# A change to a kernel

A Trainium2 kernel in raw Bass. Each change is traced through the code before it is run; then its result is given, and at the end why.

## The inputs

From the reference program:

~~~python
D_MODEL = 2048
BATCH = 1
SEQ = 128
DEPTH = 1
DEC_BATCH = 1
DEC_SEQ = 512
PAST_LEN = 256
GRID_W = 64
N_HEADS = 16
N_KV_HEADS = 4
HEAD_DIM = 128
Q_GROUP = N_HEADS // N_KV_HEADS
ATTN_WIDTH = N_HEADS * HEAD_DIM
KV_WIDTH = N_KV_HEADS * HEAD_DIM
WINDOW = 128
BLOCK = 128
CONV_WIDTH = D_MODEL // 2
CONV_KERNEL = 31
N_EXPERTS = 16
D_EXPERT = D_MODEL // 2
EC_FACTOR = 2
ROPE_BASE = 10000.0
EPS = 1e-6
N_MOD = 6
NEG = -1e30
SPLITS = (2 * CONV_WIDTH,
          2 * CONV_WIDTH + ATTN_WIDTH,
          2 * CONV_WIDTH + ATTN_WIDTH + KV_WIDTH,
          2 * CONV_WIDTH + ATTN_WIDTH + 2 * KV_WIDTH,
          2 * CONV_WIDTH + ATTN_WIDTH + 2 * KV_WIDTH + D_MODEL)
IN_COLS = 2 * CONV_WIDTH + ATTN_WIDTH + 2 * KV_WIDTH + 2 * D_MODEL
kernel_name = "hybrid_diffusion_conformer_swa_ec_step"
_drawn_inputs = setup_inputs
def setup_inputs(seed: int = 0) -> dict:
    key = jax.random.key(seed)
    ks = jax.random.split(key, 32)
    f32 = jnp.float32
    nrm = lambda k, shp, s: jax.random.normal(k, shp, f32) * s
    D = D_MODEL
    return {
        "x_prompt": nrm(ks[0], (BATCH, SEQ, D), 1.0),
        "x_sample": nrm(ks[1], (DEC_BATCH, DEC_SEQ, D), 1.0),
        "c": nrm(ks[2], (DEC_BATCH, D), 1.0),
        "cache_k": nrm(ks[3], (DEC_BATCH, DEPTH, PAST_LEN, N_KV_HEADS, HEAD_DIM), 1.0),
        "cache_v": nrm(ks[4], (DEC_BATCH, DEPTH, PAST_LEN, N_KV_HEADS, HEAD_DIM), 1.0),
        "c_ctx": nrm(ks[5], (D,), 1.0),
        "w_ada": nrm(ks[6], (DEPTH, D, N_MOD * D), 0.5 * D ** -0.5),
        "b_ada": nrm(ks[7], (DEPTH, N_MOD * D), 0.01),
        "norm1_g": 1.0 + nrm(ks[8], (DEPTH, D), 0.01),
        "w_in": nrm(ks[9], (DEPTH, D, IN_COLS), D ** -0.5),
        "conv_dw": nrm(ks[10], (DEPTH, CONV_KERNEL, CONV_WIDTH), CONV_KERNEL ** -0.5),
        "conv_dw_b": nrm(ks[11], (DEPTH, CONV_WIDTH), 0.01),
        "conv_ln_g": 1.0 + nrm(ks[12], (DEPTH, CONV_WIDTH), 0.01),
        "conv_ln_b": nrm(ks[13], (DEPTH, CONV_WIDTH), 0.01),
        "w_conv_out": nrm(ks[14], (DEPTH, CONV_WIDTH, D), CONV_WIDTH ** -0.5),
        "attn_sink": nrm(ks[15], (DEPTH, N_HEADS), 0.5),
        "w_attn_out": nrm(ks[16], (DEPTH, ATTN_WIDTH, D), ATTN_WIDTH ** -0.5),
        "w_out": nrm(ks[17], (DEPTH, D, D), D ** -0.5),
        "norm2_g": 1.0 + nrm(ks[18], (DEPTH, D), 0.01),
        "w_router": nrm(ks[19], (DEPTH, D, N_EXPERTS), D ** -0.5),
        "b_router": nrm(ks[20], (DEPTH, N_EXPERTS), 0.01),
        "w_exp_gate": nrm(ks[21], (DEPTH, N_EXPERTS, D, D_EXPERT), D ** -0.5),
        "w_exp_up": nrm(ks[22], (DEPTH, N_EXPERTS, D, D_EXPERT), D ** -0.5),
        "w_exp_down": nrm(ks[23], (DEPTH, N_EXPERTS, D_EXPERT, D), D_EXPERT ** -0.5),
        "final_norm_g": 1.0 + nrm(ks[24], (D,), 0.01),
    }
def setup_inputs(seed=0):
    import zlib
    import numpy as np
    out = dict(_drawn_inputs(seed))
    spreads = {}
    factors = {'cache_k': 6.151,
     'cache_v': 5.115,
     'b_ada': 4.327,
     'norm1_g': 5.971,
     'conv_dw_b': 8.0,
     'conv_ln_g': 8.0,
     'conv_ln_b': 8.0,
     'attn_sink': 8.0,
     'norm2_g': 8.0,
     'b_router': 8.0,
     'final_norm_g': 5.661}
    for name, (base, spread) in spreads.items():
        noise = np.random.default_rng([zlib.crc32(name.encode()), seed]).standard_normal(out[name].shape)
        drawn = base * np.exp(spread * noise) if base else spread * noise
        out[name] = __import__('jax').numpy.asarray(drawn.astype(out[name].dtype))
    for name, factor in factors.items():
        out[name] = (out[name] * factor).astype(out[name].dtype)
    return out
~~~

## The kernel

This version passes the check below. Parts that the changes do not touch are left out, as marked.

~~~python
import concourse.bass as bass
from concourse import mybir
from concourse.alu_op_type import AluOpType as ALU
F32 = mybir.dt.float32
F32R = mybir.dt.float32r
ACT = mybir.ActivationFunctionType
AX = mybir.AxisListType.X
ds = bass.ds
D = 2048
KT = D // 128
NL = 512
NC = 128
N = NL + NC
PAST = 256
NH, NKV, HD = 16, 4, 128
GROUP = NH // NKV
CW = D // 2
CT = CW // 128
TAPS = 31
PAD = TAPS // 2
NE = 16
FT = (D // 2) // 128
CAPL, CAPC = 2 * NL // NE, 2 * NC // NE
CAP = CAPL + CAPC
EPS = 1e-6
SCALE = HD ** -0.5
NEG = -1e30
HALF = N // 2
ZW = PAD + NL + 2 * PAD + NC + PAD
CO = ZW - 2 * PAD
UNIT = 2048
RAW, SPL = 4, 2
A1, QN, GN, SN, TN, CN, ON = 2 * KT, 24, 16, 32, 16, 8, 16
ADA = 6 * KT
U = 4
US = 8
G_Q = A1
G_G = G_Q + QN
G_S = G_G + GN
G_T = G_S + 3 * SN
G_C = G_T + TN
G_O = G_C + CN
G_E = G_O + ON
CREDIT = SPL
SLOTS = 2 * CAP
LAT0 = (0, SLOTS - CAPL)
CTX0 = (CAPL, CAP)
AHEAD = 3
PHASES = (KT, KT, FT, FT)
PIECES = sum(PHASES)
BODIES = NE // 4
BODY_PIECES, BODY_SCATTERS, BODY_INNERS = 4 * PIECES, 4 * 2 * KT, 4 * 2
OLD_ITEMS = 7
BODY_TURNS = 2 * (4 + KT // 2 + 4)
class Step:
    def __init__(self):
        self.pair = self.piece = self.scatter = self.turn = self.turned = self.slots_done = self.inner = self.outer = 0
        self.what = None
    def now(self, *what):
        self.what = what
        return self
def raw_use(first, stride, body, i, k):
    at = first + stride * k
    return at % RAW, at // RAW + i * (body * stride // RAW)
def build(nc, a, out):
    def sem(name):
        return nc.alloc_semaphore(name)
    base = 16512
    X0 = base
# ... lines 70 to 74 left out
    def at(name, shape, dtype, offset):
        offset = (offset + 31) // 32 * 32
        names[name] = nc.alloc_sbuf_tensor_at(name, shape, dtype, offset=offset)
        size = 4
        for x in shape[1:]:
            size *= x
        assert offset + size <= Z0, (name, offset + size)
        return names[name], offset + size
    hhi, o = at("hhi", [128, KT, N], F32R, X0)
    hlo, o = at("hlo", [128, KT, N], F32R, o)
    raw, o = at("raw", [128, RAW, UNIT], F32, R0)
# ... lines 86 to 88 left out
    SMALL = o
    mod, o = at("mod", [128, ADA, 2], F32, o)
    bada, o = at("bada", [128, ADA], F32, o)
    cond, o = at("cond", [128, KT, 2], F32, o)
# ... lines 93 to 99 left out
    ident, o = at("ident", [128, 128], F32, o)
    ones, o = at("ones", [128, 128], F32, o)
    mx, o = at("mx", [128, 2], F32, o)
    nm, o = at("nm", [128, 1], F32, o)
    dn, o = at("dn", [128, 3], F32, o)
    rd, o = at("rd", [128, 2], F32, o)
    brt, o = at("brt", [16, 1], F32, o)
    gates, o = at("gates", [128, 4], F32, o)
    xin, o = at("xin", [128, KT, N], F32, Y0)
    t1, o = at("t1", [128, N], F32, o)
    t2, o = at("t2", [128, N], F32, o)
    t3, o = at("t3", [128, N], F32, o)
    t4, o = at("t4", [128, N], F32, o)
    rstd, o = at("rstd", [128, N], F32, o)
    assert o <= SMALL
    zt, o = at("zt", [128, CT, ZW], F32, Y0)
    ctmp, o = at("ctmp", [128, CO], F32, o)
    ktg, o = at("ktg", [128, N + PAST], F32, o)
    vg, o = at("vg", [128, (N + PAST) // 128, HD], F32, o)
    qh, o = at("qh", [128, 2, N], F32, o)
    sm, o = at("sm", [128, 384], F32, o)
    pe_, o = at("pexp", [128, 640], F32, o)
    pn, o = at("pn", [128, 640], F32, o)
    pt_sb, o = at("pt_sb", [128, 640], F32, o)
    ao, o = at("ao", [128, 2, 128], F32, o)
    th, o = at("th", [128, 2, N], F32, o)
    mask, o = at("mask", [128, 384], F32, o)
    assert o <= SMALL, (o, SMALL)
    cost, o = at("cost", [128, N], F32, Y0)
    sint, o = at("sint", [128, N], F32, o)
    ra, o = at("ra", [128, N], F32, o)
    rb, o = at("rb", [128, N], F32, o)
    rbs, o = at("rbs", [128, N], F32, o)
    ro, o = at("ro", [128, N], F32, o)
# ... lines 134 to 138 left out
    ahi, o = at("ahi", [128, CT, N], F32R, Y0 + CT * ZW * 4)
    gl, o = at("gl", [128, 2, N], F32, o)
    att4, _ = at("att4", [128, 4, N], F32, o - 2 * N * 4)
    mo, o = at("mo", [128, 2, N], F32, o)
    lt1, o = at("lt1", [128, N], F32, o)
    lt2, o = at("lt2", [128, N], F32, o)
    assert o <= SMALL, (o, SMALL)
    ls1, _ = at("ls1", [128, 672], F32, Y0 + CT * ZW * 4)
    ls2, _ = at("ls2", [128, 672], F32, Y0 + CT * ZW * 4 + 2688)
    ls3, _ = at("ls3", [128, 672], F32, Y0 + CT * ZW * 4 + 2 * 2688)
    lq, _ = at("lq", [128, 2, 672], F32, Y0 + CT * ZW * 4 + 3 * 2688)
    xr, o = at("xr", [128, KT, N], F32, Y0)
    YE = o
    sq, o = at("sq", [128, N], F32, YE)
    ssum, o = at("ssum", [128, N], F32, o)
    e1, o = at("e1", [128, N], F32, o)
    e2, o = at("e2", [128, N], F32, o)
    e3, o = at("e3", [128, N], F32, o)
    h2t, o = at("h2t", [128, 1, N], F32, o)
    assert o <= SMALL, (o, SMALL)
    h2, o = at("h2", [128, 5, D], F32, X0)
    xhi, o = at("xhi", [128, 2, KT, SLOTS], F32R, o)
    xlo, o = at("xlo", [128, 2, KT, SLOTS], F32R, o)
    assert o <= R0
    ehi, o = at("ehi", [128, AHEAD, 1024], F32R, S0)
    elo, o = at("elo", [128, AHEAD, 1024], F32R, o)
    hthi, o = at("hthi", [128, FT, 128], F32R, o)
    zeros, _ = at("zeros", [128, 1024], F32, o)
# ... lines 167 to 172 left out
    PW = o
    wr, _ = at("wr", [128, KT, NE], F32, S0)
# ... lines 175 to 188 left out
    pu = nc.alloc_psum_tensor("pu", [128, 4, 512], F32)
    ps = nc.alloc_psum_tensor("ps", [128, 2, 512], F32)
    pt = nc.alloc_psum_tensor("pt", [128, 2, 512], F32)
    def dr(name, shape):
        return nc.dram_tensor(name, shape, F32).ap()
# ... lines 194 to 197 left out
    mx_d = dr("mixed_a", [KT, 128, N])
    raw_loaded = [sem(f"raw_loaded{i}") for i in range(RAW)]
    raw_freed = [sem(f"raw_freed{i}") for i in range(RAW)]
    hi_ready, lo_ready = sem("hi_ready"), sem("lo_ready")
    dense_mm = sem("dense_mm")
    psum_free = [sem("psum_free0"), sem("psum_free1")]
    ada_read = sem("ada_read")
    small_loaded = sem("small_loaded")
    x_loaded = [sem(f"x_loaded{i}") for i in range(4)]
    const_made = sem("const_made")
    cond_ready = sem("cond_ready")
    sq_made, sq_summed = sem("sq_made"), sem("sq_summed")
    norm_mm, norm_t, norm_sq = sem("norm_mm"), sem("norm_t"), sem("norm_sqrt")
    vec_done = sem("vec_done")
# ... lines 212 to 251 left out
    SEGS = [(0, 0, 0, HALF), (HALF, 1, 0, NL - HALF), (NL, 1, NL - HALF, HALF)]
    def att_steps():
        return [(h, j) for h in range(GROUP) for j in range(NL // 128 + 1)]
    STEPS = att_steps()
    NS = len(STEPS)
    CUT = [NS * k // US for k in range(US + 1)]
# ... lines 258 to 261 left out
        at_ = Step()
# ... lines 263 to 298 left out
    def keys_of(j):
        lo, hi = max(0, j - 1), min(NL // 128, j + 2)
        return lo, hi
    def sync_program(sp):
        def load(src, slot, use, first=False):
            if not first:
                sp.wait_ge(raw_freed[slot], 2 * use)
            sp.dma_start(raw[:, slot, :], src).then_inc(raw_loaded[slot], 16)
        for k in range(RAW):
            load(a["w_ada"][k], k, 0, first=True)
# ... lines 309 to 329 left out
    def pool_program(pool):
        def settle():
            pool.sem_inc(pool_passed, 1)
        pool.memset(ident[:, :], 0.0).then_inc(const_made, 1)
        pool.memset(ones[:, :], 1.0 / D).then_inc(const_made, 1)
        pool.wait_ge(const_made, 2)
        pool.affine_select(out=ident[:, :], in_=ident[:, :], compare_op=ALU.not_equal, fill=1.0, base=0,
                           pattern=[[-1, 128]], channel_multiplier=1).then_inc(const_made, 1)
        for dst, name in ((cond, "cond"), (bada, "b_ada"), (norms, "norms"), (taps, "taps"), (convp, "convp"),
                          (sinks, "sinks")):
            pool.dma_start(dst[:], a[name]).then_inc(small_loaded, 16)
        pool.dma_start(brt[:, :], a["b_router"]).then_inc(small_loaded, 16)
        for c in range(4):
            pool.dma_start(xin[:, 4 * c:4 * c + 4, :], a["x"][:, 4 * c:4 * c + 4, :]).then_inc(x_loaded[c], 16)
# ... lines 344 to 347 left out
        def store_v(n):
            pool.wait_ge(v_read, n + 1)
            pool.dma_start(out["v"][n], vst[:, NL:N]).then_inc(vx_stored, 16)
            pool.wait_ge(v_tok, n + 1)
            pool.dma_start(v_d[n], vtk[:, :].rearrange("p (t d) -> p t d", d=HD)).then_inc(v_stored, 16)
        def rotate(n, dst, state=None):
            pool.wait_ge(rope_b, n + 1)
            settle()
            for q in range(4):
                s = q ^ 1
                pool.dma_start(rbs[32 * q:32 * q + 32, :], rb[32 * s:32 * s + 32, :]).then_inc(rope_swapped, 16)
            pool.wait_ge(rope_out, n + 1)
            settle()
            pool.dma_start(dst, ro[:, :]).then_inc(rope_stored, 16)
            if state is not None:
                pool.dma_start(state, ro[:, NL:N]).then_inc(rope_stored, 16)
# ... lines 364 to 369 left out
        def load_group(i):
            pool.wait_ge(rope_stored, 16 * (2 * NKV + NH))
            pool.wait_ge(v_stored, 16 * NKV)
            pool.wait_ge(att_pv, NS * i)
            settle()
            pool.dma_start(ktg[:, 0:N], kT_d[i]).then_inc(kv_loaded, 16)
            pool.dma_start(ktg[:, N:N + PAST], a["cache_k"][i]).then_inc(kv_loaded, 16)
            pool.dma_start(vg[:, 0:5, :], v_d[i]).then_inc(kv_loaded, 16)
            pool.dma_start(vg[:, 5:7, :], a["cache_v"][i]).then_inc(kv_loaded, 16)
        def load_q(i, h):
            pool.wait_ge(att_qk, NS * i + 5 * h + 5)
            settle()
            pool.dma_start(qh[:, h % 2, :], qT_d[i * GROUP + h]).then_inc(q_loaded[h % 2], 16)
# ... lines 383 to 401 left out
        def gate_load(m, which):
            pool.dma_start(gl[:, m % 2, :], th_d[which * KT + m]).then_inc(gl_loaded[m % 2], 16)
# ... lines 404 to 430 left out
        with pool.Fori(0, KT) as m:
            pool.wait_ge(fin_y, m + 1)
            settle()
            pool.dma_start(out["y"][m], xr[:, ds(m, 1), :].rearrange("p a n -> p (a n)")).then_inc(fin_stored, 16)
        pool.wait_ge(fin_stored, 16 * KT)
        pool.wait_ge(vx_stored, 16 * NKV)
        pool.wait_ge(rope_stored, 16 * (2 * NKV + NH))
    def norm_chain(vec, act_side, step, total, mean, t, r, w1, w2, width):
        n = total
        def did(ins):
            nonlocal n
            ins.then_inc(step, 1)
            n += 1
            vec.wait_ge(step, n)
# ... lines 445 to 447 left out
        did(nc.vector.tensor_tensor(w2, r, r, ALU.mult))
        did(nc.vector.tensor_tensor(w2, w2, t, ALU.mult))
        did(nc.vector.tensor_scalar(w2, w2, -0.5, 1.5, ALU.mult, ALU.add))
        did(nc.vector.tensor_tensor(r, r, w2, ALU.mult))
        return n
    def tensor_program(pe):
        def ada_unit(slot, use, read, bank):
            pe.wait_ge(raw_loaded[slot], 16 * (use + 1))
            pe.wait_ge(ada_read, read)
            for kt in range(KT):
                last = nc.tensor.matmul(bank[:, 0:2], raw[:, slot, kt * 128:kt * 128 + 128], cond[:, kt, :],
                                        start=kt == 0, stop=kt == KT - 1)
            last.then_inc(raw_freed[slot], 2)
        def dense(d, p, dk, pk, hi, lo, k0, k1, off, kts):
            for kt in range(k0, k1):
                w = off + kt * 128
                for c in range(2):
                    o = pu[:, 2 * pk + c, 0:HALF]
                    cols = slice(c * HALF, c * HALF + HALF)
                    nc.tensor.matmul(o, whi[:, dk, w:w + 128], hi[:, kt, cols], start=kt == 0, stop=False)
                    nc.tensor.matmul(o, whi[:, dk, w:w + 128], lo[:, kt, cols], start=False, stop=False)
                    last = nc.tensor.matmul(o, wlo[:, dk, w:w + 128], hi[:, kt, cols], start=False,
                                            stop=kt == kts - 1)
            if k1 == kts:
                last.then_inc(dense_mm, 1)
        def dense_start(d, p, i=0, body=0):
            pe.wait_ge(hi_ready, d + 1)
            pe.wait_ge(lo_ready, d + 1)
            pe.wait_ge(psum_free[p % 2], i * (body // 2) + (p // 2 + 1))
        def mean_over_channels(src, dst, width, signal):
            for c in range(2):
                last = nc.tensor.matmul(dst[:, c, 0:width], ones[:, :], src[:, c * width:(c + 1) * width],
                                        start=True, stop=True)
            last.then_inc(signal, 1)
        pe.sem_inc(dense_mm, CREDIT)
        pe.sem_inc(att_qk, 10)
        pe.wait_ge(const_made, 3)
        pe.wait_ge(cond_ready, 1)
        with pe.Fori(0, A1 // RAW) as i:
            for k in range(RAW):
                ada_unit(*raw_use(0, 1, RAW, i, k), i * RAW + k + 1, pu[:, k, :])
        pe.wait_ge(sq_summed, KT)
        pe.wait_ge(ada_read, RAW + A1)
        mean_over_channels(t1, pu, HALF, norm_mm)
        pe.wait_ge(h_hi, KT)
        pe.wait_ge(h_lo, KT)
        for d in range(2 * NKV):
            dense_start(d, d)
            dense(d, d, d % 2, d % 2, hhi, hlo, 0, KT, 0, KT)
            if 1 <= d <= NKV:
# ... lines 498 to 527 left out
        def turn(i, n):
            h, j = STEPS[n]
            lo, hi = keys_of(j)
            blocks = hi - lo + 2 if j < 4 else 1
            pe.wait_ge(att_pn, i * NS + (n + 1))
            pe.wait_ge(att_out, i * NS + n)
            for b in range(blocks):
                last = nc.tensor.transpose(pt[:, 0, 128 * b:128 * b + 128] if b < 4 else ps[:, 1, 0:128],
                                           pn[:, 128 * b:128 * b + 128], ident[:, :])
            last.then_inc(att_tr, 1)
        def pv(i, n):
            h, j = STEPS[n]
            lo, hi = keys_of(j)
            vs = [*range(lo, hi), 5, 6] if j < 4 else [4]
            pe.wait_ge(att_pt, i * NS + (n + 1))
            for b, v in enumerate(vs):
                last = nc.tensor.matmul(pt[:, 0, 0:128], vg[:, v, :], pt_sb[:, 128 * b:128 * b + 128],
                                        start=b == 0, stop=b == len(vs) - 1)
            last.then_inc(att_pv, 1)
        with pe.Fori(0, SN // US) as i:
            for k in range(US):
# ... lines 549 to 552 left out
                for x, n in enumerate(steps):
                    qk(i, n)
                    dense(d, d, k % 2, k % 2, hhi, hlo, cuts[x], cuts[x + 1], 0, KT)
                    turn(i, n)
                    if x < 2:
                        at_ = G_S + 3 * k + 1 + x
                        ada_unit(at_ % RAW, at_ // RAW + i * (3 * US // RAW),
                                 i * (2 * US) + (RAW + A1 + 2 * k + x), pt[:, 1, :])
                    pv(i, n)
        D_T = QN + GN + SN
        for t in range(TN):
            d = D_T + t
            dense_start(d, d)
            for kt in range(KT):
                if t == 0:
                    pe.wait_ge(attn_hi, kt + 1)
# ... lines 569 to 594 left out
        for kt in range(KT):
# ... lines 596 to 625 left out
        last.then_inc(rt_pe, 1)
        def gather(g, ready, bank, u):
            pe.wait_ge(sel_made, ready)
            pe.wait_ge(psu_lo, u + 1)
            for kt in (2 * g, 2 * g + 1):
                o = ps[:, bank, SLOTS * (kt % 2):SLOTS * (kt % 2) + SLOTS]
                for t in range(5):
                    last = nc.tensor.matmul(o, h2[:, t, kt * 128:kt * 128 + 128], oh[:, t, :], start=t == 0,
                                            stop=t == 4)
            last.then_inc(psu_mm, 1)
        def scatter(m, c, x, y_count, s):
            if k_first(m, c):
                pe.wait_ge(y_lo, y_count)
            pe.wait_ge(sc_add, s + 1)
            cols = slice(128 * (m % 8), 128 * (m % 8) + 128)
            toks = slice(HALF * c, HALF * c + HALF)
            nc.tensor.matmul(pt[:, c, 0:HALF], yhi[:, cols], oht[:, x, toks], start=True, stop=False)
            nc.tensor.matmul(pt[:, c, 0:HALF], ylo[:, cols], oht[:, x, toks], start=False,
                             stop=True).then_inc(sc_mm, 1)
        def k_first(m, c):
            return m % 8 == 0 and c == 0
# ... lines 647 to 697 left out
    RV_LOGITS = 5
    RV_AFF = 5
    RV_MASK = RV_AFF + 2 + 2 * (CAPL // 8) + 2 * (CAPC // 8) + 1
    RV_MK5 = RV_MASK + 1
    RV_END = RV_MK5 + 1
# ... lines 703 to 707 left out
    def scalar_program(act):
        def split_hi(slot, use, d, dk):
            act.wait_ge(raw_loaded[slot], 16 * (use + 1))
            act.wait_ge(dense_mm, d_done(d))
            nc.scalar.copy(whi[:, dk, :], raw[:, slot, :]).then_inc(hi_ready, 1)
            act.wait_ge(hi_ready, d + 1)
            act.sem_inc(raw_freed[slot], 1)
        def ada_read_out(slot, use, n, bank):
            act.wait_ge(raw_freed[slot], 2 * use + 2)
            act.wait_ge(small_loaded, 16 * 7)
            nc.scalar.activation(mod[:, ds(n, 1), :].rearrange("p a c -> p (a c)"), bank[:, 0:2], ACT.Identity,
                                 bias=bada[:, ds(n, 1)]).then_inc(ada_read, 1)
        act.sem_inc(ada_read, RAW)
        act.wait_ge(small_loaded, 16 * 7)
        nc.scalar.activation(cond[:, :, :], cond[:, :, :], ACT.Silu).then_inc(cond_ready, 1)
        for kt in range(KT):
            act.wait_ge(x_loaded[kt // 4], 16)
            if kt >= 2:
                act.wait_ge(sq_summed, kt - 1)
            nc.scalar.activation((t2 if kt % 2 else t3)[:, :], xin[:, kt, :], ACT.Square).then_inc(sq_made, 1)
        with act.Fori(0, A1 // RAW) as i:
            for k in range(RAW):
                ada_read_out(*raw_use(0, 1, RAW, i, k), i * RAW + k, pu[:, k, :])
        act.wait_ge(norm_t, 2)
        nc.scalar.activation(rstd[:, :], t2[:, :], ACT.Sqrt).then_inc(norm_sq, 1)
        act.wait_ge(gsc_ready, 1)
        for kt in range(KT):
            act.wait_ge(xn_ready, kt + 1)
            nc.scalar.activation(hhi[:, kt, 0:NL], xin[:, kt, 0:NL], ACT.Identity, scale=gsc[:, kt, 0:1],
                                 bias=mod[:, kt, 0:1])
            nc.scalar.activation(hhi[:, kt, NL:N], xin[:, kt, NL:N], ACT.Identity, scale=gsc[:, kt, 1:2],
                                 bias=mod[:, kt, 1:2]).then_inc(h_hi, 1)
        def ahead(i, k, body, first, stride, d0, count, nxt):
            if isinstance(i, int) and i * body + k + 2 >= count:
                if nxt is None:
                    return None
                m = i * body + k + 2 - count
                return (*raw_use(nxt, 1, U, 0, m), d0 + count + m)
            return (*raw_use(first, stride, body, i, k + 2), i * body + (d0 + k + 2))
# ... lines 747 to 750 left out
        for d in range(2 * NKV):
            if d < NKV:
# ... lines 753 to 756 left out
                nc.scalar.copy(vst[:, :].rearrange("p (c n) -> p c n", c=2),
                               pu[:, 2 * (d % 2):2 * (d % 2) + 2, 0:HALF]).then_inc(v_read, 1)
                act.wait_ge(v_read, d + 1)
                act.sem_inc(psum_free[d % 2], 1)
            if 1 <= d <= NKV:
                n = d - 1
                act.wait_ge(v_tr, n + 1)
                if n:
                    act.wait_ge(v_stored, 16 * n)
                nc.scalar.copy(vtk[:, 0:640], pt[:, :, :].rearrange("p b n -> p (b n)")[:, 0:640]).then_inc(v_tok, 1)
            split_hi(*raw_use(G_Q, 1, U, 0, d + 2), d + 2, d % 2)
        with act.Fori(2 * NKV // U, QN // U) as i:
# ... lines 769 to 771 left out
        def glu(i, k):
            n = i * U + k
            if k % 2 == 0:
                act.wait_ge(dense_mm, n + (QN + 1 + CREDIT))
                act.wait_ge(glu_z, i * (U // 2) + k // 2)
                nc.scalar.activation(gsig[:, :].rearrange("p (c n) -> p c n", c=2),
                                     pu[:, 2 * (k % 2):2 * (k % 2) + 2, 0:HALF], ACT.Sigmoid).then_inc(glu_sig, 1)
                act.wait_ge(glu_sig, i * (U // 2) + k // 2 + 1)
                act.sem_inc(psum_free[0], 1)
# ... lines 781 to 791 left out
        def softmax(i, n):
# ... lines 793 to 803 left out
            else:
                nc.scalar.activation(pe_[:, 0:NC], ps[:, 0, 0:NC], ACT.Exp, bias=nm[:, 0:1], scale=SCALE,
                                     accum_out=dn[:, 0:1])
                nc.scalar.activation(dn[:, 1:2], sinks[:, head], ACT.Exp, bias=nm[:, 0:1]).then_inc(att_exp, 1)
        def turned(i, n):
            h, j = STEPS[n]
            lo, hi = keys_of(j)
            w = 128 * (hi - lo + 2) if j < 4 else 128
            act.wait_ge(att_tr, i * NS + (n + 1))
            last = nc.scalar.copy(pt_sb[:, 0:min(w, 512)], pt[:, 0, 0:min(w, 512)])
            if w > 512:
                last = nc.scalar.copy(pt_sb[:, 512:w], ps[:, 1, 0:w - 512])
            last.then_inc(att_pt, 1)
        def head_out(i, n):
            act.wait_ge(att_pv, i * NS + (n + 1))
            if n >= 2:
                act.wait_ge(att_stored[n % 2], (i * (NS // 2) + n // 2) * 16)
            else:
                act.wait_ge(att_stored[n % 2], (i * (NS // 2)) * 16)
            nc.scalar.copy(ao[:, n % 2, :], pt[:, 0, 0:128]).then_inc(att_out, 1)
        def stage_s(i):
            for k in range(US):
                steps = list(range(CUT[k], CUT[k + 1]))
                for x, n in enumerate(steps):
                    softmax(i, n)
                    turned(i, n)
                    if x < 2:
                        at_ = G_S + 3 * k + 1 + x
                        ada_read_out(at_ % RAW, at_ // RAW + i * (3 * US // RAW), i * (2 * US) + (A1 + 2 * k + x),
                                     pt[:, 1, :])
                    head_out(i, n)
                act.wait_ge(dense_mm, i * US + (QN + GN + k + 1 + CREDIT))
                act.wait_ge(th_stored[k % 2], (i * (US // 2) + k // 2) * 16)
                nc.scalar.activation(th[:, k % 2, :].rearrange("p (c n) -> p c n", c=2),
                                     pu[:, 2 * (k % 2):2 * (k % 2) + 2, 0:HALF], ACT.Tanh,
                                     scale=0.5).then_inc(th_ready, 1)
                act.wait_ge(th_ready, i * US + (k + 1))
                act.sem_inc(psum_free[k % 2], 1)
                slot, use, d2 = ahead(i, k, US, G_S, 3, QN + GN, SN, G_T)
                split_hi(slot, use, d2, k % 2)
        with act.Fori(0, SN // US - 1) as i:
            stage_s(i)
        stage_s(SN // US - 1)
        D_T = QN + GN + SN
        act.wait_ge(dense_mm, D_T + CREDIT)
        for m in range(KT):
            act.wait_ge(attn_loaded[m % 4], 16 * (m // 4 + 1))
            nc.scalar.copy(hhi[:, m, :], att4[:, m % 4, :]).then_inc(attn_hi, 1)
        def ln_squares():
            for m in range(CT):
                act.wait_ge(ln_c, 1 + m + 1)
                if m >= 2:
                    act.wait_ge(ln_sum2, m - 1)
                nc.scalar.activation(lq[:, m % 2, 0:CO], zt[:, m, 0:CO], ACT.Square).then_inc(ln_sq, 1)
        def ln_root():
            act.wait_ge(ln_c, LN_R)
            nc.scalar.activation(ls2[:, 0:CO], ls3[:, 0:CO], ACT.Sqrt).then_inc(norm_sq, 1)
        def ln_swish():
            act.wait_ge(ln_c, LN_RSTD)
            for m in range(CT):
# ... lines 864 to 872 left out
                if m == 0:
                    act.wait_ge(ln_c, LN_RSTD + CT)
                nc.scalar.copy(ahi[:, m, :], row[:, 0:N]).then_inc(ln_hi, 1)
        def finish_split(t, base_d, first, n_next, n):
            if t + 2 < n:
                split_hi(*raw_use(first, 1, U, 0, t + 2), base_d + t + 2, t % 2)
            elif n_next is not None:
                split_hi(*raw_use(n_next, 1, U, 0, t + 2 - n), base_d + t + 2, t % 2)
# ... lines 881 to 889 left out
        for m in range(KT):
            act.wait_ge(mix_sum, m + 1)
            nc.scalar.copy(hhi[:, m, :], (lt2 if m % 2 else lt1)[:, 0:N]).then_inc(mix_hi, 1)
            if m % 2:
                c = m // 2
# ... lines 895 to 903 left out
        for kt in range(KT):
# ... lines 905 to 910 left out
            nc.scalar.activation(h2t[:, 0, NL:N], row[:, NL:N], ACT.Identity, scale=gsc[:, kt, 1:2],
                                 bias=mod[:, 3 * KT + kt, 1:2]).then_inc(h2_act, 1)
            if kt >= 1:
                turned_hi(kt - 1)
        turned_hi(KT - 1)
        act.wait_ge(h2_tr, KT)
        nc.scalar.activation(lgT[:, :], ps[0:16, :, :].rearrange("p b n -> p (b n)")[:, 0:N], ACT.Identity,
                             bias=brt[:, 0:1]).then_inc(rt_act, 1)
        act.wait_ge(rt_vec, 2)
        nc.scalar.activation(sm5[:, :, :], sm5[:, :, :], ACT.Exp).then_inc(rt_act, 1)
        act.wait_ge(rt_vec, RV_END)
        def piece_hi(i, slot):
            unit, use = raw_use(G_E, 1, BODY_PIECES // 2, i, slot // 2)
            act.wait_ge(raw_loaded[unit], 16 * (use + 1))
            cols = slice(1024 * (slot % 2), 1024 * (slot % 2) + 1024)
            nc.scalar.copy(ehi[:, slot % 3, :], raw[:, unit, cols]).then_inc(ex_hi, 1)
        def gather_hi(g, buf, bank, u):
            act.wait_ge(psu_mm, u + 1)
            v = ps[:, bank, 0:2 * SLOTS].rearrange("p (k s) -> p k s", k=2)
            nc.scalar.copy(xhi[:, buf, 2 * g:2 * g + 2, :], v).then_inc(psu_hi, 1)
        def outer_hi(x, h, pieces, scattered, turned):
            act.wait_ge(ex_mm, pieces)
            act.wait_ge(sc_mm, scattered)
            act.wait_ge(psu_lo, turned + 2)
            nc.scalar.activation(yhi[:, :].rearrange("p (c n) -> p c n", c=2), pu[:, 2 * h:2 * h + 2, :],
                                 ACT.Identity, scale=gates[:, x:x + 1]).then_inc(y_hi, 1)
        for n in range(AHEAD):
            piece_hi(0, n)
        for g in range(KT // 2):
            gather_hi(g, 0, g % 2, g)
        def experts(i, last_body):
            for st in body_steps():
# ... lines 943 to 947 left out
                elif kind == "slots":
                    act.wait_ge(psu_mm, i * BODY_TURNS + (KT // 2 + st.turn + 1))
                    if h == 0:
                        nc.scalar.copy(oht[:, x, 0:256], ps[:, st.turn % 2, 0:256]).then_inc(psu_hi, 1)
                    else:
                        nc.scalar.copy(oht[:, x, NL:N], ps[:, st.turn % 2, 0:NC]).then_inc(psu_hi, 1)
                elif kind == "gather":
                    gather_hi(k, (st.pair + 1) % 2, st.turn % 2, i * BODY_TURNS + (KT // 2 + st.turn))
# ... lines 956 to 959 left out
                elif kind == "inner":
                    act.wait_ge(ex_mm, i * BODY_PIECES + st.piece)
                    nc.scalar.activation(hid[:, :], pu[:, 2 * h, :], ACT.Silu).then_inc(hid_silu, 1)
                elif kind == "outer":
                    outer_hi(x, h, i * BODY_PIECES + st.piece, i * BODY_SCATTERS + st.scatter,
# ... lines 965 to 969 left out
        for kt in range(KT):
# ... lines 971 to 976 left out
    def d_done(d):
        D_C = QN + GN + SN + TN
        if isinstance(d, int):
            prev = d - SPL
            if prev < D_C:
                return prev + 1 + CREDIT
            if prev < D_C + CN:
                return D_C + 2 * (prev - D_C + 1) + CREDIT
            return prev + CN + 1 + CREDIT
        return d + (1 + CREDIT - SPL)
    LN_R = 1 + CT + 2
    LN_RSTD = LN_R + 4
    ln_sum2 = sem("ln_sum2")
    def turned_hi(kt):
        nc.scalar.wait_ge(h2_tr, kt + 1)
        nc.scalar.copy(h2[:, :, kt * 128:kt * 128 + 128],
                       pu[:, 2 * (kt % 2):2 * (kt % 2) + 2, :].rearrange("p b n -> p (b n)")[:, 0:640]
                       .rearrange("p (t c) -> p t c", c=128)).then_inc(h2_hi, 1)
    def vector_program(vec):
        chain = [0]
        def link(ins):
            chain[0] += 1
            ins.then_inc(vec_done, 1)
            vec.wait_ge(vec_done, chain[0])
        def split_lo(slot, use, d, dk):
            vec.wait_ge(hi_ready, d + 1)
            nc.vector.tensor_tensor(wlo[:, dk, :], raw[:, slot, :], whi[:, dk, :].bitcast(F32),
                                    ALU.subtract).then_inc(lo_ready, 1)
            vec.wait_ge(lo_ready, d + 1)
            vec.sem_inc(raw_freed[slot], 1)
# ... lines 1007 to 1010 left out
        for kt in range(KT):
# ... lines 1012 to 1020 left out
        nc.vector.reciprocal(t2[:, :], t4[:, :]).then_inc(norm_t, 1)
        vec.wait_ge(norm_sq, 1)
        link(nc.vector.tensor_tensor(t3[:, :], rstd[:, :], rstd[:, :], ALU.mult))
        link(nc.vector.tensor_tensor(t3[:, :], t3[:, :], t4[:, :], ALU.mult))
        link(nc.vector.tensor_scalar(t3[:, :], t3[:, :], -0.5, 1.5, ALU.mult, ALU.add))
        link(nc.vector.tensor_tensor(rstd[:, :], rstd[:, :], t3[:, :], ALU.mult))
        vec.wait_ge(ada_read, RAW + A1)
        vec.wait_ge(small_loaded, 16 * 7)
        nc.vector.tensor_scalar(negsink[:, :], sinks[:, :], -1.0, None, ALU.mult)
        nc.vector.scalar_tensor_tensor(out=gsc[:, :, :], in0=mod[:, KT:2 * KT, :], scalar=1.0,
                                       in1=norms[:, 0, :, :], op0=ALU.add, op1=ALU.mult).then_inc(gsc_ready, 1)
        for kt in range(KT):
            nc.vector.tensor_tensor(xin[:, kt, :], xin[:, kt, :], rstd[:, :], ALU.mult).then_inc(xn_ready, 1)
        vec.wait_ge(gsc_ready, 1)
        for kt in range(KT):
# ... lines 1036 to 1121 left out
        def normalise(i, n):
            h, j = STEPS[n]
            lo, hi = keys_of(j)
            w = 128 * (hi - lo) + PAST if j < 4 else NC
            v = i * (4 * NS) + 4 * n
            vec.wait_ge(att_exp, i * NS + (n + 1))
            nc.vector.reduce_sum(rd[:, 0:1], dn[:, 0:3 if j < 4 else 2], AX).then_inc(att_v, 1)
            vec.wait_ge(att_v, v + 3)
            nc.vector.reciprocal(rd[:, 1:2], rd[:, 0:1]).then_inc(att_v, 1)
            vec.wait_ge(att_v, v + 4)
            vec.wait_ge(att_tr, i * NS + n)
            nc.vector.tensor_scalar(pn[:, 0:w], pe_[:, 0:w], rd[:, 1:2], None, ALU.mult).then_inc(att_pn, 1)
# ... lines 1134 to 1153 left out
        def stage_s(i):
            for k in range(US):
                steps = list(range(CUT[k], CUT[k + 1]))
                for x, n in enumerate(steps):
                    maxima(i, n)
                    normalise(i, n)
                    conv(i, k, x, len(steps))
                vec.wait_ge(dense_mm, i * US + (QN + GN + k + 1 + CREDIT))
                slot, use, d2 = ahead(i, k, US, G_S, 3, QN + GN, SN, G_T)
                split_lo(slot, use, d2, k % 2)
        with vec.Fori(0, SN // US - 1) as i:
            stage_s(i)
        stage_s(SN // US - 1)
        D_T = QN + GN + SN
        vec.wait_ge(ada_read, RAW + ADA)
        nc.vector.tensor_scalar(ghalf[:, :, :], mod[:, 2 * KT:3 * KT, :], 0.5, None, ALU.mult)
        link(nc.vector.scalar_tensor_tensor(out=gsc[:, :, :], in0=mod[:, 4 * KT:5 * KT, :], scalar=1.0,
                                            in1=norms[:, 1, :, :], op0=ALU.add, op1=ALU.mult))
        for m in range(KT):
            vec.wait_ge(attn_hi, m + 1)
            nc.vector.tensor_tensor(hlo[:, m, :], att4[:, m % 4, :], hhi[:, m, :].bitcast(F32),
                                    ALU.subtract).then_inc(attn_lo, 1)
        def finish_split(t, base_d, first, n_next, n):
            if t + 2 < n:
                split_lo(*raw_use(first, 1, U, 0, t + 2), base_d + t + 2, t % 2)
            elif n_next is not None:
                split_lo(*raw_use(n_next, 1, U, 0, t + 2 - n), base_d + t + 2, t % 2)
        lnc = [0]
        def ln(ins):
            lnc[0] += 1
            ins.then_inc(ln_c, 1)
        def ln_link(ins):
            ln(ins)
            vec.wait_ge(ln_c, lnc[0])
        def ln_mean():
            vec.wait_ge(conv_done, TAPS * CT)
            nc.vector.tensor_reduce(ls1[:, 0:CO], zt[:, :, 0:CO].rearrange("p m c -> p c m"), AX,
                                    ALU.add).then_inc(ln_sum, 1)
        def ln_centre():
# ... lines 1193 to 1197 left out
            for m in range(CT):
                vec.wait_ge(ln_sq, m + 1)
                row = lq[:, m % 2, 0:CO]
                if m == 0:
                    nc.vector.tensor_copy(ls1[:, 0:CO], row).then_inc(ln_sum2, 1)
                else:
                    vec.wait_ge(ln_sum2, m)
                    nc.vector.tensor_tensor(ls1[:, 0:CO], ls1[:, 0:CO], row, ALU.add).then_inc(
                        ln_sum2 if m < CT - 1 else ln_sum, 1)
        def ln_rstd():
# ... lines 1208 to 1220 left out
        def ln_low():
            for m in range(CT):
                vec.wait_ge(ln_hi, m + 1)
                row = lt2 if m % 2 else lt1
                nc.vector.tensor_tensor(alo[:, m, :], row[:, 0:N], ahi[:, m, :].bitcast(F32),
                                        ALU.subtract).then_inc(ln_lo, 1)
# ... lines 1227 to 1247 left out
        for m in range(KT):
            p = D_T + TN + m
            vec.wait_ge(dense_mm, p + 1 + CREDIT)
            use = KT // 2 + m // 2 + 1
            vec.wait_ge(gl_loaded[m % 2], 16 * use)
            vec.wait_ge(ml_loaded[m % 2], 16 * (m // 2 + 1))
            row = (lt2 if m % 2 else lt1)[:, 0:N]
# ... lines 1255 to 1259 left out
            vec.sem_inc(psum_free[m % 2], 1)
            nc.vector.tensor_tensor(row, row, mo[:, m % 2, :], ALU.add).then_inc(mix_sum, 1)
            vec.wait_ge(mix_hi, m + 1)
            nc.vector.tensor_tensor(hlo[:, m, :], row, hhi[:, m, :].bitcast(F32), ALU.subtract).then_inc(mix_lo, 1)
            if m % 2:
                finish_split(m // 2, D_T + TN, G_C, G_O, CN)
# ... lines 1266 to 1285 left out
        def ntl(ins):
            nt[0] += 1
            ins.then_inc(norm_t, 1)
            vec.wait_ge(norm_t, nt[0])
# ... lines 1290 to 1301 left out
        for kt in range(KT):
# ... lines 1303 to 1306 left out
        def rt(ins):
            rv[0] += 1
            ins.then_inc(rt_vec, 1)
            vec.wait_ge(rt_vec, rv[0])
# ... lines 1311 to 1345 left out
        nc.vector.memset(gates[:, :], 0.0).then_inc(zeroed, 1)
        nc.vector.memset(pu[:, 2:4, :], 0.0).then_inc(zeroed, 1)
        vec.wait_ge(zeroed, 7)
        vec.sem_inc(psu_lo, 2)
        vec.sem_inc(sc_add, 2)
        vec.sem_inc(y_lo, 1)
        def select(pair):
            b4 = [128, 4, CAPL]
            for x in range(2):
                e = pair * 2 + x
                at_ = ds(e, 1) if not isinstance(e, int) else slice(e, e + 1)
                lat, ctx = LAT0[x], CTX0[x]
                nc.vector.tensor_tensor(oh[:, 0:4, lat:lat + CAPL], posm[:, 0:4, at_].to_broadcast(b4),
                                        iota[:, 0:CAPL].unsqueeze(1).to_broadcast(b4), ALU.is_equal)
                last = nc.vector.tensor_tensor(oh[:, 4, ctx:ctx + CAPC], posm[:, 4, at_].to_broadcast([128, CAPC]),
                                               iota[:, 0:CAPC], ALU.is_equal)
            last.then_inc(sel_made, 1)
        def piece_lo(n, slot):
            vec.wait_ge(ex_hi, n + 1)
            cols = slice(1024 * (slot % 2), 1024 * (slot % 2) + 1024)
            unit = (G_E + slot // 2) % RAW
            nc.vector.tensor_tensor(elo[:, slot % 3, :], raw[:, unit, cols], ehi[:, slot % 3, :].bitcast(F32),
                                    ALU.subtract).then_inc(ex_lo, 1)
            if slot % 2:
                vec.wait_ge(ex_lo, n + 1)
                vec.sem_inc(raw_freed[unit], 2)
        def gather_lo(g, buf, bank, u):
            vec.wait_ge(psu_hi, u + 1)
            v = ps[:, bank, 0:2 * SLOTS].rearrange("p (k s) -> p k s", k=2)
            nc.vector.tensor_tensor(xlo[:, buf, 2 * g:2 * g + 2, :], v, xhi[:, buf, 2 * g:2 * g + 2, :].bitcast(F32),
                                    ALU.subtract).then_inc(psu_lo, 1)
        def scatter_add(m, c, s):
            vec.wait_ge(sc_mm, s + 1)
            for t0, cc, c0, c1 in SEGS:
                if cc == c:
                    w = 1 if t0 >= NL else 0
                    last = nc.vector.scalar_tensor_tensor(out=xr[:, m, t0:t0 + c1 - c0], in0=pt[:, c, c0:c1],
                                                          scalar=mod[:, 5 * KT + m, w:w + 1],
                                                          in1=xr[:, m, t0:t0 + c1 - c0], op0=ALU.mult, op1=ALU.add)
            last.then_inc(sc_add, 1)
        def outer_lo(x, h, n):
            vec.wait_ge(y_hi, n + 1)
            nc.vector.scalar_tensor_tensor(out=ylo[:, :].rearrange(c2, c=2), in0=pu[:, 2 * h:2 * h + 2, :],
                                           scalar=gates[:, x:x + 1],
                                           in1=yhi[:, :].bitcast(F32).rearrange(c2, c=2), op0=ALU.mult,
                                           op1=ALU.subtract).then_inc(y_lo, 1)
# ... lines 1392 to 1396 left out
        def experts(i, last_body):
            for st in body_steps():
# ... lines 1399 to 1422 left out
                elif kind == "inner":
                    vec.wait_ge(hid_silu, i * BODY_INNERS + (st.inner + 1))
                    nc.vector.tensor_tensor(hid[:, :], hid[:, :], pu[:, 2 * h + 1, :], ALU.mult).then_inc(hid_done, 1)
                elif kind == "outer":
                    outer_lo(x, h, i * BODY_INNERS + st.outer)
# ... lines 1428 to 1434 left out
        for kt in range(KT):
# ... lines 1436 to 1443 left out
        def fin(ins):
            fc[0] += 1
            ins.then_inc(fin_c, 1)
            vec.wait_ge(fin_c, fc[0])
# ... lines 1448 to 1454 left out
        for kt in range(KT):
# ... lines 1456 to 1459 left out
        def _(sp):
            sync_program(sp)
        @block.gpsimd
        def _(pool):
            pool_program(pool)
        @block.tensor
        def _(pe):
            tensor_program(pe)
        @block.scalar
        def _(act):
            scalar_program(act)
        @block.vector
        def _(vec):
            vector_program(vec)
def laid_out(x):
    import numpy as np
    def f(v):
        return np.ascontiguousarray(v)
    def blocks(w, m=1):
        k, n = w.shape
        v = w.reshape(k // 128, 128, n // 128 // m, m, 128).transpose(2, 1, 3, 0, 4)
        return f(v).reshape(n // 128 // m, 128, -1)
    def per_channel(v):
        return f(np.asarray(v).reshape(-1, 128).T)
# ... lines 1484 to 1510 left out
    def columns(w, m):
        k, n = w.shape
        return w.reshape(k // 128, 128, n // m, m).transpose(2, 0, 1, 3)
# ... lines 1514 to 1516 left out
        both = np.concatenate([g, u], axis=3).reshape(2 * KT, 128, 1024)
# ... lines 1518 to 1543 left out
def kernel(**inputs):
# ... lines 1545 to 1550 left out
    for name, v in host.items():
        arrays[f"in_{name}"] = v
        args[name] = nc.dram_tensor(f"in_{name}", v.shape, F32, kind="ExternalInput").ap()
    outs = {"y": (KT, 128, N), "k": (NKV, 128, NC), "v": (NKV, 128, NC)}
    oaps = {n: nc.dram_tensor(f"out_{n}", s, F32, kind="ExternalOutput").ap() for n, s in outs.items()}
# ... lines 1556 to 1563 left out
~~~

## The check

Each version is built for the chip and then run in the instruction-level simulator with its race detector on. The run must end, and the outputs must be finite and agree with the reference within bounds. A version can fail by a data race, a semaphore race, a deadlock, NaN or inf, wrong values, a read of memory that it has not written, or a refusal by the build. The simulator fills memory that was never written with NaN and refuses most reads of bytes that still belong to an earlier tile.

## Change 1, to the kernel above

~~~diff
--- before.py
+++ after.py
@@ -105,13 +105,15 @@
     rd, o = at("rd", [128, 2], F32, o)
     brt, o = at("brt", [16, 1], F32, o)
     gates, o = at("gates", [128, 4], F32, o)
+    row4, _ = at("row4", [128, RAW, 128], F32, X0)
+    row1, _ = at("row1", [128, 128], F32, SMALL - 512)
     xin, o = at("xin", [128, KT, N], F32, Y0)
     t1, o = at("t1", [128, N], F32, o)
     t2, o = at("t2", [128, N], F32, o)
     t3, o = at("t3", [128, N], F32, o)
     t4, o = at("t4", [128, N], F32, o)
     rstd, o = at("rstd", [128, N], F32, o)
-    assert o <= SMALL
+    assert o <= SMALL - 512
     zt, o = at("zt", [128, CT, ZW], F32, Y0)
     ctmp, o = at("ctmp", [128, CO], F32, o)
     ktg, o = at("ktg", [128, N + PAST], F32, o)
@@ -124,7 +126,7 @@
     ao, o = at("ao", [128, 2, 128], F32, o)
     th, o = at("th", [128, 2, N], F32, o)
     mask, o = at("mask", [128, 384], F32, o)
-    assert o <= SMALL, (o, SMALL)
+    assert o <= SMALL - 512, (o, SMALL)
     cost, o = at("cost", [128, N], F32, Y0)
     sint, o = at("sint", [128, N], F32, o)
     ra, o = at("ra", [128, N], F32, o)
@@ -142,7 +144,7 @@
     mo, o = at("mo", [128, 2, N], F32, o)
     lt1, o = at("lt1", [128, N], F32, o)
     lt2, o = at("lt2", [128, N], F32, o)
-    assert o <= SMALL, (o, SMALL)
+    assert o <= SMALL - 512, (o, SMALL)
     ls1, _ = at("ls1", [128, 672], F32, Y0 + CT * ZW * 4)
     ls2, _ = at("ls2", [128, 672], F32, Y0 + CT * ZW * 4 + 2688)
     ls3, _ = at("ls3", [128, 672], F32, Y0 + CT * ZW * 4 + 2 * 2688)
@@ -155,7 +157,7 @@
     e2, o = at("e2", [128, N], F32, o)
     e3, o = at("e3", [128, N], F32, o)
     h2t, o = at("h2t", [128, 1, N], F32, o)
-    assert o <= SMALL, (o, SMALL)
+    assert o <= SMALL - 512, (o, SMALL)
     h2, o = at("h2", [128, 5, D], F32, X0)
     xhi, o = at("xhi", [128, 2, KT, SLOTS], F32R, o)
     xlo, o = at("xlo", [128, 2, KT, SLOTS], F32R, o)
@@ -202,6 +204,7 @@
     dense_mm = sem("dense_mm")
     psum_free = [sem("psum_free0"), sem("psum_free1")]
     ada_read = sem("ada_read")
+    ada_turned, mod_ready = sem("ada_turned"), sem("mod_ready")
     small_loaded = sem("small_loaded")
     x_loaded = [sem(f"x_loaded{i}") for i in range(4)]
     const_made = sem("const_made")
@@ -451,12 +454,14 @@
         did(nc.vector.tensor_tensor(r, r, w2, ALU.mult))
         return n
     def tensor_program(pe):
-        def ada_unit(slot, use, read, bank):
+        def ada_unit(slot, use, read, bank, row):
             pe.wait_ge(raw_loaded[slot], 16 * (use + 1))
             pe.wait_ge(ada_read, read)
             for kt in range(KT):
-                last = nc.tensor.matmul(bank[:, 0:2], raw[:, slot, kt * 128:kt * 128 + 128], cond[:, kt, :],
+                last = nc.tensor.matmul(bank[0:2, 0:128], cond[:, kt, :], raw[:, slot, kt * 128:kt * 128 + 128],
                                         start=kt == 0, stop=kt == KT - 1)
+            if row is not None:
+                last = nc.tensor.transpose(bank[:, 128:130], row, ident[0:2, 0:2])
             last.then_inc(raw_freed[slot], 2)
         def dense(d, p, dk, pk, hi, lo, k0, k1, off, kts):
             for kt in range(k0, k1):
@@ -483,11 +488,17 @@
         pe.sem_inc(att_qk, 10)
         pe.wait_ge(const_made, 3)
         pe.wait_ge(cond_ready, 1)
-        with pe.Fori(0, A1 // RAW) as i:
+        for k in range(RAW):
+            ada_unit(*raw_use(0, 1, RAW, 0, k), k + 1, pu[:, k, :], None)
+        with pe.Fori(1, A1 // RAW) as i:
             for k in range(RAW):
-                ada_unit(*raw_use(0, 1, RAW, i, k), i * RAW + k + 1, pu[:, k, :])
+                ada_unit(*raw_use(0, 1, RAW, i, k), i * RAW + k + 1, pu[:, k, :], row4[0:2, k, :])
         pe.wait_ge(sq_summed, KT)
         pe.wait_ge(ada_read, RAW + A1)
+        for k in range(RAW):
+            last = nc.tensor.transpose(pu[:, k, 128:130], row4[0:2, k, :], ident[0:2, 0:2])
+        last.then_inc(ada_turned, 1)
+        pe.wait_ge(mod_ready, 1)
         mean_over_channels(t1, pu, HALF, norm_mm)
         pe.wait_ge(h_hi, KT)
         pe.wait_ge(h_lo, KT)
@@ -557,8 +568,10 @@
                     if x < 2:
                         at_ = G_S + 3 * k + 1 + x
                         ada_unit(at_ % RAW, at_ // RAW + i * (3 * US // RAW),
-                                 i * (2 * US) + (RAW + A1 + 2 * k + x), pt[:, 1, :])
+                                 i * (2 * US) + (RAW + A1 + 2 * k + x), pt[:, 1, :], row1[0:2, :])
                     pv(i, n)
+        pe.wait_ge(ada_read, RAW + ADA)
+        nc.tensor.transpose(pt[:, 1, 128:130], row1[0:2, :], ident[0:2, 0:2]).then_inc(ada_turned, 1)
         D_T = QN + GN + SN
         for t in range(TN):
             d = D_T + t
@@ -712,11 +725,16 @@
             nc.scalar.copy(whi[:, dk, :], raw[:, slot, :]).then_inc(hi_ready, 1)
             act.wait_ge(hi_ready, d + 1)
             act.sem_inc(raw_freed[slot], 1)
-        def ada_read_out(slot, use, n, bank):
+        def add_bias(n, bank):
+            at_ = slice(n, n + 1) if isinstance(n, int) else ds(n, 1)
+            return nc.scalar.activation(mod[:, at_, :].rearrange("p a c -> p (a c)"), bank[:, 128:130], ACT.Identity,
+                                        bias=bada[:, at_])
+        def ada_read_out(slot, use, n, bank, row):
             act.wait_ge(raw_freed[slot], 2 * use + 2)
-            act.wait_ge(small_loaded, 16 * 7)
-            nc.scalar.activation(mod[:, ds(n, 1), :].rearrange("p a c -> p (a c)"), bank[:, 0:2], ACT.Identity,
-                                 bias=bada[:, ds(n, 1)]).then_inc(ada_read, 1)
+            last = nc.scalar.copy(row, bank[0:2, 0:128])
+            if n is not None:
+                last = add_bias(n, bank)
+            last.then_inc(ada_read, 1)
         act.sem_inc(ada_read, RAW)
         act.wait_ge(small_loaded, 16 * 7)
         nc.scalar.activation(cond[:, :, :], cond[:, :, :], ACT.Silu).then_inc(cond_ready, 1)
@@ -725,9 +743,17 @@
             if kt >= 2:
                 act.wait_ge(sq_summed, kt - 1)
             nc.scalar.activation((t2 if kt % 2 else t3)[:, :], xin[:, kt, :], ACT.Square).then_inc(sq_made, 1)
-        with act.Fori(0, A1 // RAW) as i:
+        for k in range(RAW):
+            ada_read_out(*raw_use(0, 1, RAW, 0, k), None, pu[:, k, :], row4[0:2, k, :])
+        with act.Fori(1, A1 // RAW) as i:
             for k in range(RAW):
-                ada_read_out(*raw_use(0, 1, RAW, i, k), i * RAW + k, pu[:, k, :])
+                ada_read_out(*raw_use(0, 1, RAW, i, k), i * RAW + (k - RAW), pu[:, k, :], row4[0:2, k, :])
+        act.wait_ge(ada_read, RAW + A1)
+        nc.scalar.copy(row1[0:2, :], row4[0:2, RAW - 1, :])
+        act.wait_ge(ada_turned, 1)
+        for k in range(RAW):
+            last = add_bias(A1 - RAW + k, pu[:, k, :])
+        last.then_inc(mod_ready, 1)
         act.wait_ge(norm_t, 2)
         nc.scalar.activation(rstd[:, :], t2[:, :], ACT.Sqrt).then_inc(norm_sq, 1)
         act.wait_ge(gsc_ready, 1)
@@ -829,8 +855,8 @@
                     turned(i, n)
                     if x < 2:
                         at_ = G_S + 3 * k + 1 + x
-                        ada_read_out(at_ % RAW, at_ // RAW + i * (3 * US // RAW), i * (2 * US) + (A1 + 2 * k + x),
-                                     pt[:, 1, :])
+                        ada_read_out(at_ % RAW, at_ // RAW + i * (3 * US // RAW), i * (2 * US) + (A1 + 2 * k + x - 1),
+                                     pt[:, 1, :], row1[0:2, :])
                     head_out(i, n)
                 act.wait_ge(dense_mm, i * US + (QN + GN + k + 1 + CREDIT))
                 act.wait_ge(th_stored[k % 2], (i * (US // 2) + k // 2) * 16)
@@ -844,6 +870,8 @@
         with act.Fori(0, SN // US - 1) as i:
             stage_s(i)
         stage_s(SN // US - 1)
+        act.wait_ge(ada_turned, 2)
+        add_bias(ADA - 1, pt[:, 1, :]).then_inc(mod_ready, 1)
         D_T = QN + GN + SN
         act.wait_ge(dense_mm, D_T + CREDIT)
         for m in range(KT):
@@ -1024,7 +1052,7 @@
         link(nc.vector.tensor_tensor(t3[:, :], t3[:, :], t4[:, :], ALU.mult))
         link(nc.vector.tensor_scalar(t3[:, :], t3[:, :], -0.5, 1.5, ALU.mult, ALU.add))
         link(nc.vector.tensor_tensor(rstd[:, :], rstd[:, :], t3[:, :], ALU.mult))
-        vec.wait_ge(ada_read, RAW + A1)
+        vec.wait_ge(mod_ready, 1)
         vec.wait_ge(small_loaded, 16 * 7)
         nc.vector.tensor_scalar(negsink[:, :], sinks[:, :], -1.0, None, ALU.mult)
         nc.vector.scalar_tensor_tensor(out=gsc[:, :, :], in0=mod[:, KT:2 * KT, :], scalar=1.0,
@@ -1165,7 +1193,7 @@
             stage_s(i)
         stage_s(SN // US - 1)
         D_T = QN + GN + SN
-        vec.wait_ge(ada_read, RAW + ADA)
+        vec.wait_ge(mod_ready, 2)
         nc.vector.tensor_scalar(ghalf[:, :, :], mod[:, 2 * KT:3 * KT, :], 0.5, None, ALU.mult)
         link(nc.vector.scalar_tensor_tensor(out=gsc[:, :, :], in0=mod[:, 4 * KT:5 * KT, :], scalar=1.0,
                                             in1=norms[:, 1, :, :], op0=ALU.add, op1=ALU.mult))
~~~

### Trace

1. The hunks, in order.
- `row4` [128, 4, 128] at `X0`, aliasing `hhi`; `row1` [128, 128] at `SMALL - 512`.
- Four space asserts tightened to `SMALL - 512`.
- New semaphores `ada_turned`, `mod_ready`.
- `ada_unit`: operands swapped, output `bank[0:2, 0:128]`; optional transpose of `row` into `bank[:, 128:130]`, which now carries `raw_freed += 2`.
- PE phase A: trip 0 peeled, trips 1 to 7 transpose `row4[0:2, k]`; four tail transposes, `ada_turned`, wait `mod_ready >= 1`.
- PE stage S: `row1` passed; tail transpose after `ada_read >= RAW + ADA`.
- ACT: `add_bias` reads `bank[:, 128:130]`; `ada_read_out` copies `bank[0:2, 0:128]` into `row`; `small_loaded` wait dropped there.
- ACT phase A: peeled trip, index `i*RAW + (k - RAW)`, copy `row4[0:2, 3]` to `row1`, tail `add_bias` 28 to 31.
- ACT stage S: index lowered by 1; tail `add_bias(95)`.
- Vector waits `mod_ready >= 1` and `>= 2` replace the `ada_read` waits.

2. Operands. The matmul has stationary `cond[:, kt, :]` [128, 2] and moving `raw` [128, 128], so the output is [2, 128] fp32, inside one bank. The transpose takes `row` [2, 128] and `ident[0:2, 0:2]`, both from partition 0, and writes [128, 2] fp32 at byte 512 of the same bank. The ACT copy goes from PSUM to SBUF on partitions 0:2. All are legal memories for their engines. `ident` is ready through `const_made >= 3`.

3. Does the transpose spoil the group's sum? It follows the `stop` matmul. The Trainium skill, PSUM, states that a first matmul clears the written-bits and not the data, so columns 0:128 keep their values for ACT. The next unit's `start=kt == 0` overwrites them.

4. Phase A counts. RAW = 4, A1 = 32; ACT seeds `ada_read` with 4. Unit u = 4i + k waits `ada_read >= u + 1`, which means read-outs 0 to u - 4 are complete. Trip 0: units 0 to 3 pass at once, no transpose; ACT waits `raw_freed[k] >= 2` and copies into `row4[k]`, with the increment on the copy. Trip 1, k = 0: PE waits 5, so read-out 0 is done, and it transposes unit 0; ACT waits `raw_freed[0] >= 4`, overwrites `row4[0]` with unit 4, and `add_bias(0)` writes `mod[0]`. Trip 7, k = 3: PE waits 32, transposes unit 27, ACT writes `mod[27]`. The overwrite of `row4[k]` follows the transpose's own increment, which closes the write-after-read. The copy carries no increment from trip 1 on, but it precedes `add_bias` on ACT; the Trainium skill, PSUM, calls the ScalarE queue strict FIFO, so `ada_read` covers it.

5. Phase A tail. PE waits `ada_read >= 36` (4 + 32), transposes units 28 to 31, raises `ada_turned` to 1. ACT waits 1, writes `mod[28..31]`, raises `mod_ready`. PE waits it before `mean_over_channels` writes `pu` banks 0 and 1 (HALF = 320 covers columns 128:130). That bank reuse is ordered.

6. The dropped `small_loaded` wait: `act.wait_ge(small_loaded, 16 * 7)` still stands before the Silu, ahead of every `add_bias`, so `bada` has landed.

7. Alias of `row4` with `hhi`, 2048 bytes at `X0`. ACT's first `hhi` write waits `gsc_ready`, behind `mod_ready >= 1`, behind `ada_turned`, which ends all PE reads of `row4`. The ACT read of `row4[0:2, 3]` is earlier on the same queue and precedes the instruction that raises `mod_ready`. No `row4` read remains afterwards.

8. The seed copy `nc.scalar.copy(row1[0:2, :], row4[0:2, RAW - 1, :])` waits `ada_read >= 36`, so unit 31 is in `row4[3]`. It has no increment of its own. Its first reader is the stage S transpose at i = 0, k = 0, x = 0, whose wait `ada_read >= 36` was met before the copy. Is it unordered? The PE passed `pe.wait_ge(mod_ready, 1)` long before, and that increment sits on a later ACT instruction. The order holds.

9. Do other tensors cover `row1`, bytes `SMALL - 512` to `SMALL`? It lives from the end of phase A to the end of stage S. The `xin`, `zt`, `ahi` and `xr` groups now assert `o <= SMALL - 512`. The sizes: `xin` group 40960 + 5 × 2560 = 53760; ZW = 700, `zt` group 22400 + 2688 + 3584 + 3584 + 5120 + 1536 + 7680 + 1024 + 5120 + 1536 = 54272; `xr` group 40960 + 6 × 2560 = 56320. For the `ahi` group, `att4` starts at `gl` and spans 10240 bytes, over `gl` and `mo`; the sum is 22400 + 20480 + 5120 + 5120 + 5120 = 58240. `Y0`, `SMALL`, `alo` and the rest of the `cost` group lie in left-out lines, so the totals cannot be set against the limit. The printed part of the `cost` group is 15360 bytes, far below the others.

10. Stage S counts. SN / US = 4 trips, 16 units each, 64 units, A1 + 64 = 96 = ADA. Local unit j = 16i + 2k + x waits `ada_read >= 36 + j`, so read-out j - 1 is complete, bank `pt[:, 1]` is free and `row1` holds unit 31 + j. ACT index is 16i + 32 + 2k + x - 1 = 31 + j, which matches. j = 0: transposes unit 31, ACT rewrites `mod[31]` with the same value and stores unit 32. j = 30: `mod[61]`. j = 63: `mod[94]`, `row1` takes unit 95. PE waits 100, transposes, `ada_turned` = 2, ACT writes `mod[95]`, `mod_ready` = 2.

11. The rewrite of `mod[31]` against the vector read `mod[:, KT:2 * KT, :]`: ACT waited `gsc_ready >= 1`, raised by that read, well before stage S. Ordered.

12. The last ACT `stage_s(3)` has integer i, so `add_bias` takes the slice branch; inside the loop it takes `ds`. Both give [128, 2].

13. After the tail: who next touches `pt[:, 1]`? The PE enters the T stage, waiting `attn_hi >= kt + 1` at t = 0, and ACT raises `attn_hi` after `add_bias(95)`. Every later PE write to `pt` is behind that. The ACT copy `pt[...][:, 0:640]` covers bank 1 columns 0:128 only, after `v_tr`, before stage S. During stage S `turn` and `pv` use bank 0 of `pt`, a different bank. The uses inside `conv`, `maxima` and `softmax` are left out.

14. Vector readers of `mod[32..95]` wait `mod_ready >= 2`; each value of `mod_ready` and `ada_turned` has one increment, and the second is far behind the first wait through `gsc_ready`. No cycle: PE waits `mod_ready` 1, which needs only `ada_turned` 1, raised just before.

15. Weighing. No printed line gives a race, a wrong index or an unwritten read. The open points are the tightened asserts, whose margins cannot be formed, and the un-incremented ACT copies. The riskiest new access is the first stage S transpose of `row1`, closed by `pe.wait_ge(mod_ready, 1)`. The forecast is a pass, with a build refusal or a race as the remaining risks.

Verdict before the run: it passes the check (chance of passing: 66 in 100).

### Result

The version passed the check.

## Why change 1 passed

A near version failed with a data race:

~~~text
PsumBankConflict: PSUM bank conflict (core 0): PE WRITE(pu) and the earlier Activation READ(pu) both use PSUM bank 3, partitions 0-31, and nothing orders them: the earlier instruction is Activation instruction #78 and engine PE is only synchronized with Activation instructions through #77.
Prior Instruction I-10792 : ACT TensorCopy out=[dt.float32@row1_73_set:[[128, 2], [1, 128]]] in=[dt.float32@pu_set+1536:[[2048, 2], [1, 128]]] 
[cut]
~~~

From that version to this one:

~~~diff
--- before.py
+++ after.py
@@ -458,9 +458,9 @@
             pe.wait_ge(raw_loaded[slot], 16 * (use + 1))
             pe.wait_ge(ada_read, read)
-            if row is not None:
-                nc.tensor.transpose(bank[:, 128:130], row, ident[0:2, 0:2])
             for kt in range(KT):
                 last = nc.tensor.matmul(bank[0:2, 0:128], cond[:, kt, :], raw[:, slot, kt * 128:kt * 128 + 128],
                                         start=kt == 0, stop=kt == KT - 1)
+            if row is not None:
+                last = nc.tensor.transpose(bank[:, 128:130], row, ident[0:2, 0:2])
             last.then_inc(raw_freed[slot], 2)
         def dense(d, p, dk, pk, hi, lo, k0, k1, off, kts):
@@ -749,5 +749,6 @@
             for k in range(RAW):
                 ada_read_out(*raw_use(0, 1, RAW, i, k), i * RAW + (k - RAW), pu[:, k, :], row4[0:2, k, :])
-        nc.scalar.copy(row1[0:2, :], pu[0:2, RAW - 1, 0:128])
+        act.wait_ge(ada_read, RAW + A1)
+        nc.scalar.copy(row1[0:2, :], row4[0:2, RAW - 1, :])
         act.wait_ge(ada_turned, 1)
         for k in range(RAW):
~~~

The weak place is the seed copy into `row1` after phase A. It has no increment, and it runs while the PE, released by `pe.wait_ge(ada_read, RAW + A1)` at 36, issues the four tail transposes into `pu[:, k, 128:130]`.

The near version used `nc.scalar.copy(row1[0:2, :], pu[0:2, RAW - 1, 0:128])`. The message prints this copy: output `row1`, input `pu_set+1536`, which is 3 × 512, bank 3. The PE was synchronised only through Activation #77, the `add_bias` that raises `ada_read` to 36 (1 Silu + 16 squares + 4 copies + 7 × 4 × 2 = 77); the copy is #78. The PE write is cut from the message; the only PE write to `pu` bank 3 between the wait for 36 and `pe.wait_ge(mod_ready, 1)` is the tail transpose with k = 3.

The rule comes from the message, and the Trainium skill, PSUM, agrees: two engines in one bank and one 32-partition quadrant must be ordered even on disjoint columns, here 0:128 against 128:130.

This version copies from `row4[0:2, RAW - 1, :]` in SBUF, which the PE only reads at that time. ACT then touches no `pu` bank between `ada_read` = 36 and `act.wait_ge(ada_turned, 1)`. The added `act.wait_ge(ada_read, RAW + A1)` orders the copy after ACT's own write of unit 31 into `row4`; no run of this copy without that wait is shown. The diff also moves the transpose in `ada_unit` behind the matmuls; the message does not concern that move, and no run shown tests it alone.

On a chip. No chip run of this version is shown, and a pass in the simulator leaves that open.

The trace in hindsight. Steps 4, 5, 8 and 10 decided it: the counts 36, 36 + j, 31 + j and 100 recount correctly. Step 8 checked the seed copy's source and its first reader, but no step set that copy against the concurrent tail transposes, where the near version failed; step 15 named the `row1` transpose as riskiest instead. Step 9 could not close, since `Y0` and `SMALL` are left out; the build settles that the tightened asserts hold. Step 13's "Every later PE write to `pt` is behind that" follows from the printed `pe.wait_ge(attn_hi, kt + 1)`. The run settles that the checker accepts the un-incremented ACT copies as covered by a later increment.

To carry over. When a change adds a ScalarE read of PSUM after the instruction whose increment releases the PE, check whether the PE's next writes fall in the same bank and quadrant, whatever the columns.
